# A change to a kernel

A Trainium2 kernel in Tile. Each change is traced through the code before it is run; then its result is given, and at the end why.

## The inputs

From the reference program:

~~~python
D_MODEL = 1024
BATCH = 1
SEQ = 256
DEPTH = 4
N_MIXERS = 3
N_GDN = (DEPTH + 2) // 3
N_SB = (DEPTH + 1) // 3
N_DSA = DEPTH // 3
D_FF = 2816
NORM_EPS = 1e-6
ROPE_THETA = 500000.0
Q_BLOCK = 128
GDN_HEADS = 8
GDN_HEAD_DIM = 128
GDN_DIM = GDN_HEADS * GDN_HEAD_DIM
GDN_CONV = 4
GDN_CHUNK = 64
GDN_IN = 4 * GDN_DIM + 2 * GDN_HEADS
SB_HEADS = 8
SB_HEAD_DIM = 128
SB_DIM = SB_HEADS * SB_HEAD_DIM
DSA_HEADS = 8
DSA_Q_RANK = 384
DSA_KV_RANK = 256
DSA_ROPE_DIM = 32
DSA_NOPE_DIM = 96
DSA_QK_DIM = DSA_ROPE_DIM + DSA_NOPE_DIM
DSA_V_DIM = 128
DSA_IDX_HEADS = 8
DSA_IDX_DIM = 64
DSA_TOPK_MAX = 256
DSA_IN = DSA_Q_RANK + DSA_KV_RANK + DSA_ROPE_DIM + DSA_IDX_DIM + DSA_IDX_HEADS
DEPTH_2 = 2
GRID_W = 64
CTX_LEN = 256
HEAD_DIM = 64
NA_HEADS = D_MODEL // 2 // HEAD_DIM
NA_WIN_ROWS = 8
NA_WIN_COLS = 16
DIFF_HEAD_DIM = 64
DIFF_V_DIM = 2 * DIFF_HEAD_DIM
DIFF_HEADS = D_MODEL // 2 // DIFF_V_DIM
NA_WIDTH = NA_HEADS * HEAD_DIM
DIFF_V_WIDTH = DIFF_HEADS * DIFF_V_DIM
def setup_inputs(seed=0):
    out = dict(first_inputs(seed))
    for name, value in second_inputs(seed + 1).items():
        if name != "x":
            out[name + "_2"] = value
    return out
def setup_inputs(seed=0):
    import zlib
    import numpy as np
    out = dict(_drawn_inputs(seed))
    spreads = {}
    factors = {'dsa_ckv_norm': 7.393, 'na_rpb_2': 5.021}
    for name, (base, spread) in spreads.items():
        noise = np.random.default_rng([zlib.crc32(name.encode()), seed]).standard_normal(out[name].shape)
        drawn = base * np.exp(spread * noise) if base else spread * noise
        out[name] = jnp.asarray(drawn.astype(out[name].dtype))
    for name, factor in factors.items():
        out[name] = (out[name] * factor).astype(out[name].dtype)
    return out
~~~

## The kernel

This version passes the check below. Parts that the changes do not touch are left out, as marked.

~~~python
import math
from contextlib import ExitStack
import numpy as np
import concourse.bass as bass
import concourse.tile as tile
from concourse import mybir
F32 = mybir.dt.float32
F32R = mybir.dt.float32r
BF16 = mybir.dt.bfloat16
I32 = mybir.dt.int32
U8 = mybir.dt.uint8
AF = mybir.ActivationFunctionType
ALU = mybir.AluOpType
AX = mybir.AxisListType
PSUM = bass.MemoryType.PSUM
DRAM = bass.MemoryType.DRAM
P = 128
D = 1024
FF = 2816
NF = FF // 256
# ... lines 21 to 25 left out
class Net:
    def __init__(self, tc, es, a):
        self.tc, self.nc, self.a = tc, tc.nc, a
        pool = lambda name, **k: es.enter_context(tc.tile_pool(name=name, bufs=1, **k))
        self.cp = pool("const")
        self.wp = pool("weights")
        self.sp = pool("work")
        self.pp = pool("psum", space=PSUM)
        self.dp = pool("dram", space=DRAM)
        nc = self.nc
        self.x = [self.cp.tile([P, D], F32, tag=f"x{m}", name=f"x{m}") for m in range(2)]
        self.ident = self.cp.tile([P, P], F32, tag="ident", name="ident")
        self.ones = self.cp.tile([P, P], F32, tag="ones", name="ones")
        nc.sync.dma_start(self.ident, a["c_ident"])
        nc.gpsimd.memset(self.ones, 1.0)
    def ps(self, tag, name=None):
        return self.pp.tile([P, 512], F32, tag=tag, name=name or tag, bufs=4 if tag == "acc" else 2)
    def t1(self, name, dt=F32):
        return self.sp.tile([P, 256], dt, tag="t1", name=name, bufs=6)
    def t2(self, name, dt=F32):
        return self.sp.tile([P, 512], dt, tag="t2", name=name, bufs=6)
    def m8(self, name, dt=F32):
        return self.sp.tile([P, 2048], dt, tag="m8", name=name, bufs=8)
    def small(self, name, n=16, dt=F32, bufs=2):
        if n <= 32:
            return self.sp.tile([P, 32], dt, tag="sm", name=name, bufs=40)[:, :n]
        return self.sp.tile([P, n], dt, tag=name, name=name, bufs=bufs)
    def cst(self, name):
        return self.sp.tile([P, 512], F32, tag="cst", name=name, bufs=1)
    def bcast(self, row, name):
        t = self.sp.tile([P, D], F32, tag="bc", name=name, bufs=4)
        self.nc.sync.dma_start(t, row.partition_broadcast(P))
        return t
    def rsqrt(self, y, v, name="rsq"):
        nc = self.nc.vector
        n = v.shape[1]
        t = self.small(name + "t", 16)[:, :n]
        h = self.small(name + "h", 16)[:, :n]
# ... lines 64 to 71 stand in the diff
        sq = self.sp.tile([P, D], BF16, tag="t2", name="sq", bufs=6)
        st = self.small(f"st{m}", 4)
        nc.scalar.activation(sq, x, AF.Square, accum_out=st[:, 0:1])
        nc.vector.tensor_scalar(st[:, 1:2], st[:, 0:1], 1.0 / D, EPS, op0=ALU.mult, op1=ALU.add)
        self.rsqrt(st[:, 2:3], st[:, 1:2], f"rs{m}")
        return st[:, 2:3]
    def split(self, hi, lo, src):
        self.nc.scalar.copy(hi, src)
        self.nc.vector.tensor_sub(lo, src, hi.bitcast(F32))
    def to_feature(self, src, hi, lo, k0, m):
        p = self.ps("tr")
        for k in range(4):
            self.nc.tensor.transpose(p[:, k * P:(k + 1) * P], src[:, k * P:(k + 1) * P], self.ident)
        ms = slice(m * P, (m + 1) * P)
        self.split(hi[:, k0:k0 + 4, ms], lo[:, k0:k0 + 4, ms], p.rearrange("p (k t) -> p k t", k=4))
    def xtiles(self):
        return (self.sp.tile([P, 8, 256], F32R, tag="xTh", name="xTh", bufs=1),
                self.sp.tile([P, 8, 256], F32R, tag="xTl", name="xTl", bufs=1))
    def norm(self, x, g, shift=None, defer=False, out=None):
# ... lines 91 to 93 left out
        for m in range(2):
            if not defer:
                rs.append(self.rstd(x[m], m))
            for n in range(2):
                sl = slice(n * 512, (n + 1) * 512)
# ... lines 99 to 111 left out
        raw = self.wp.tile([P, 2048], F32, tag="wraw", name="wraw", bufs=3)
        hi = self.wp.tile([P, 2048], F32R, tag="whi", name="whi", bufs=3)
# ... lines 114 to 119 left out
        mm = self.nc.tensor.matmul
        (ah, al), (bh, bl) = lhs, rhs
        mm(p, ah, bh, start=start, stop=False)
        mm(p, ah, bl, start=False, stop=False)
        mm(p, al, bh, start=False, stop=stop)
    def load_k(self, src, nk, cw, kpg):
        out = []
        for k0 in range(0, nk, kpg):
            kn = min(kpg, nk - k0)
            h, l = self.weights(src(k0, kn), kn, cw)
            out += [(h[:, k], l[:, k]) for k in range(kn)]
        return out
    def proj(self, x, src, nk, cw, evac, kpg=4, tag="acc", tiles=range(2)):
# ... lines 133 to 140 left out
    def proj_t(self, x, src, nk, cw, evac, kpg=4, tag="acc", sub=P):
        w = self.load_k(src, nk, cw, kpg)
        xh, xl = x
        for c in range(0, cw // sub):
            if c % 2 == 0:
                bank = self.ps(tag)
            p = bank[:sub, (c % 2) * 256:(c % 2 + 1) * 256]
            for k in range(nk):
                h, l = w[k]
                cs = slice(c * sub, (c + 1) * sub)
                self.mm3t(p, (h[:, cs], l[:, cs]), (xh[:, k, :], xl[:, k, :]), k == 0, k == nk - 1)
            evac(c, p)
    def mm3t(self, p, w, x, start, stop):
        mm = self.nc.tensor.matmul
        (wh, wl), (xh, xl) = w, x
        mm(p, wh, xh, start=start, stop=False)
        mm(p, wh, xl, start=False, stop=False)
        mm(p, wl, xh, start=False, stop=stop)
    def add_out(self, x, w_out, oh, ol, gate=None):
        nc = self.nc
        for n in range(2):
            sl = slice(n * 512, (n + 1) * 512)
            def evac(m, p):
                if gate is not None:
                    t = self.t2("og")
                    nc.vector.tensor_mul(t, p, gate[:, sl])
                    nc.vector.tensor_add(x[m][:, sl], t, x[m][:, sl])
                else:
                    nc.vector.tensor_add(x[m][:, sl], p, x[m][:, sl])
# ... lines 170 to 172 left out
        for kg in range(2):
# ... lines 174 to 181 left out
        p = self.ps("gu")
# ... lines 183 to 191 left out
    def ffn(self, x, wgu, wd, g, shift=None, gate=None):
        nc, mm = self.nc, self.nc.tensor.matmul
        defer = shift is None
        xh, xl, rs = self.norm(x, g, shift, defer)
        def gate_up(f):
            w = self.gu_weights(wgu, f)
            pt = self.ps("tr")
            for m in range(2):
                h = self.hidden((xh, xl), w, m, rs[m] if defer else None)
                for j in range(2):
                    o = j * 256 + m * P
                    nc.tensor.transpose(pt[:, o:o + P], h[:, j * P:(j + 1) * P], self.ident)
            hh, hl = self.t2("hh", F32R), self.t2("hl", F32R)
            self.split(hh, hl, pt)
            return hh, hl
        acc = [[self.ps("acc") for n in range(2)] for m in range(2)]
        def down(f, hT):
            hh, hl = hT
            h, l = self.weights(wd[f], 2, 1024)
            for m in range(2):
                for n in range(2):
                    ns = slice(n * 512, (n + 1) * 512)
                    for k in range(2):
                        ms = slice(k * 256 + m * P, k * 256 + (m + 1) * P)
                        self.mm3(acc[m][n], (hh[:, ms], hl[:, ms]), (h[:, k, ns], l[:, k, ns]),
                                 f == 0 and k == 0, f == NF - 1 and k == 1)
# ... lines 218 to 223 stand in the diff
        down(NF - 1, prev)
        for m in range(2):
            for n in range(2):
                sl = slice(n * 512, (n + 1) * 512)
                if gate is None:
                    nc.vector.scalar_tensor_tensor(x[m][:, sl], acc[m][n], 0.5, x[m][:, sl], op0=ALU.mult, op1=ALU.add)
                else:
                    t = self.t2("fg")
                    nc.vector.scalar_tensor_tensor(t, acc[m][n], 0.5, gate[:, sl], op0=ALU.mult, op1=ALU.mult)
                    nc.vector.tensor_add(x[m][:, sl], t, x[m][:, sl])
    def gdn(self, j, g):
        nc, mm, a = self.nc, self.nc.tensor.matmul, self.a
        v_ = nc.vector
        H = 8
        w_in = a["gdn_w_zba"][j]
        x = self.norm(self.x, g)[:2]
        cst = self.cst("gdn_cst")
        nc.gpsimd.dma_start(cst[:, :2 * P], a["c_gdn"])
        utri, madd, ng, cw = cst[:, :P], cst[:, P:2 * P], cst[:, 2 * P:3 * P], cst[:, 3 * P:3 * P + 96]
        msk = self.sp.tile([P, 6 * P], U8, tag="msk", name="gdn_msk", bufs=1)
        mf = self.m8("mskf")[:, :6 * P]
        nc.gpsimd.dma_start(mf, a["c_gdn_mask"])
        nc.gpsimd.tensor_copy(msk, mf)
        nc.gpsimd.dma_start(cw, a["gdn_conv"][j])
        cw = cw.rearrange("p (t w) -> p t w", w=4)
        par = self.small("gpar", 16, bufs=1)
        nc.gpsimd.dma_start(par[:, 0:8], a["gdn_dt_bias"][j].partition_broadcast(P))
        nc.gpsimd.dma_start(par[:, 8:16], a["gdn_a_log"][j].partition_broadcast(P))
# ... lines 252 to 258 stand in the diff
                    nc.scalar.activation(sz[:, m, c0:1024], p[:, :330], AF.Silu)
# ... lines 260 to 268 stand in the diff
        hb = lambda c: c[:, None, :].to_broadcast([P, 2, H])
        b, t = col("g_b"), col("g_t")
        v_.tensor_copy(two(b), ba[:, :, 0:8])
        v_.tensor_add(two(t), ba[:, :, 8:16], hb(par[:, 0:8]))
        nea = self.small("g_ea", 8)
        nc.scalar.activation(nea, par[:, 8:16], AF.Exp)
        ab, e = self.small("g_ab", 32), self.small("g_e", 32)
        v_.scalar_tensor_tensor(ab[:, :16], b, -1.0, b, op0=ALU.mult, op1=ALU.max)
        v_.scalar_tensor_tensor(ab[:, 16:], t, -1.0, t, op0=ALU.mult, op1=ALU.max)
        nc.scalar.activation(e, ab, AF.Exp, scale=-1.0)
        beta, d = col("g_beta"), col("g_d")
        v_.tensor_scalar(d, e[:, :16], 1.0, None, op0=ALU.add)
# ... lines 281 to 285 left out
        v_.tensor_scalar(s, ea, 2.0, None, op0=ALU.add)
# ... lines 287 to 292 left out
        v_.scalar_tensor_tensor(q, q, 1.0, s, op0=ALU.add, op1=ALU.mult)
        v_.tensor_scalar(t, t, 0.0, None, op0=ALU.max)
        v_.scalar_tensor_tensor(t, q, 2.0, t, op0=ALU.mult, op1=ALU.add)
        gg = col("g_g")
        v_.scalar_tensor_tensor(two(gg), two(t), -1.0, hb(nea), op0=ALU.mult, op1=ALU.mult)
        p = self.ps("tr")
# ... lines 299 to 304 left out
        for h in range(H):
            if h % 4 == 0:
                dec.append(self.m8("dec")[:, :1536].rearrange("p (h i) -> p h i", h=4))
            if h % 2 == 0:
                p = self.ps("tr")
            for m in range(2):
                o = (h % 2) * 256 + m * P
                c = m * 8 + h
                mm(p[:, o:o + P], gg[:, c:c + 1].to_broadcast([P, P]), utri, start=True, stop=True)
            if h % 2 == 1:
                tm = self.t2("tm")
                v_.tensor_add(tm.rearrange("p (q i) -> p q i", q=4), p.rearrange("p (q i) -> p q i", q=4),
                              madd[:, None, :].to_broadcast([P, 4, P]))
                for hh in (h - 1, h):
                    o = (hh % 2) * 256
                    dh = dec[-1][:, hh % 4]
                    nc.scalar.activation(dh[:, :P], tm[:, o:o + P], AF.Exp, bias=ngl[:, hh:hh + 1])
# ... lines 322 to 369 stand in the diff
            for c in range(4):
                dh = dec[hg][:, c]
                p = self.ps("acc")
                mm(p, qk[:, c, 0, :P], qk[:, c].rearrange("p c t -> p (c t)"), start=True, stop=True)
                v_.scalar_tensor_tensor(ua0[hg][:, c], p.rearrange("p (c i) -> p c i", c=2), nb[:, c:c + 1],
                                        dh[:, None, :256].to_broadcast([P, 2, 256]), op0=ALU.mult, op1=ALU.mult)
                if c % 2 == 0:
                    p1 = self.ps("acc")
                pp = p1[:, (c % 2) * 256:(c % 2 + 1) * 256].rearrange("p (c i) -> p c i", c=2)
# ... lines 379 to 440 stand in the diff
        for hg in range(2):
# ... lines 442 to 450 stand in the diff
                mm(hp(p, h), ua0[hg][:, h % 4, 0, P:], hp(w0, h), start=True, stop=True)
            r1 = self.t2("r1")
# ... lines 453 to 459 stand in the diff
                for h in hn:
                    mm(hp(p, h), ua0[hg][:, h % 4, 1, m * P:(m + 1) * P], hp(w0, h), start=True, stop=m == 0)
                    if m:
                        mm(hp(p, h), ua1[:, h, 1, :], hp(w1, h), start=False, stop=True)
                v_.tensor_tensor(o[:, m, sl].rearrange("p (h d) -> p h d", h=4), p.rearrange("p (h d) -> p h d", h=4),
                                 nsq[:, m * 8 + hg * 4:m * 8 + hg * 4 + 4, None].to_broadcast([P, 4, P]), op=ALU.mult)
        oh, ol = self.xtiles()
        for m in range(2):
            sq = self.sp.tile([P, D], F32, tag="bc", name="osq", bufs=4)
            nc.gpsimd.tensor_tensor(sq, o[:, m], o[:, m], op=ALU.mult)
            ss, rr = self.small("o_ss", 8), self.small("o_r", 8)
            ov = o[:, m].rearrange("p (h d) -> p h d", h=H)
            v_.tensor_reduce(ss, sq.rearrange("p (h d) -> p h d", h=H), AX.X, ALU.add)
            v_.tensor_scalar(ss, ss, 1.0 / P, EPS, op0=ALU.mult, op1=ALU.add)
            self.rsqrt(rr, ss, "ors")
            nc.gpsimd.tensor_tensor(sz[:, m], sz[:, m], o[:, m], op=ALU.mult)
            v_.tensor_tensor(ov, sz[:, m].rearrange("p (h d) -> p h d", h=H), rr[:, :, None].to_broadcast([P, H, P]), op=ALU.mult)
# ... lines 477 to 482 stand in the diff
        scale = P ** -0.5
        x = self.norm(self.x, g)[:2]
        cst = self.cst("sb_cst")
        nc.gpsimd.dma_start(cst[:, :3 * P], a["c_sb"])
        later, madd, mone = cst[:, :P], cst[:, P:2 * P], cst[:, 2 * P:3 * P]
        src = lambda c: lambda k0, kn: a["sb_w_in"][j, c, k0 // 4]
# ... lines 489 to 491 left out
        def to_sbuf(t, h0):
            def evac(c, p):
                nc.scalar.copy(t[:, h0 + c], p)
            return evac
        for n in range(2):
            self.proj_t(x, src(2 + n), 8, 512, to_sbuf(k, n * 4))
            self.proj_t(x, src(n), 8, 512, to_sbuf(q, n * 4))
        for n in range(2):
            def evac(m, p):
                v_.tensor_copy(v[:, m, n * 512:(n + 1) * 512], p)
            self.proj(x, src(4 + n), 8, 512, evac)
        oh, ol = self.xtiles()
        for h in range(8):
            z = self.ps("acc")
# ... lines 506 to 520 left out
            s = self.ps("acc")
# ... lines 522 to 526 left out
            p = self.ps("tr")[:, :256]
            hs = slice(h * P, (h + 1) * P)
# ... lines 529 to 532 left out
    def rope(self, out1, out2, x1, x2, cos, sin, shape, tmp):
        nc = self.nc
        t1, t2 = tmp
        nc.vector.tensor_mul(t1, x1, cos)
        nc.gpsimd.tensor_tensor(t2, x2, sin, op=ALU.mult)
        nc.vector.tensor_sub(out1, t1, t2)
        nc.vector.tensor_mul(t1, x2, cos)
        nc.gpsimd.tensor_tensor(t2, x1, sin, op=ALU.mult)
        nc.vector.tensor_add(out2, t1, t2)
    def transposed(self, src, n, evac, tag="tr"):
# ... lines 543 to 546 left out
    def dsa(self, j, g):
        nc, mm, a = self.nc, self.nc.tensor.matmul, self.a
        v_ = nc.vector
        H = 8
        cst = self.cst("dsa_cst")
# ... lines 552 to 556 left out
        gn = self.sp.tile([P, D], F32, tag="bc", name="dsa_g", bufs=4)
        for o, n, name in ((0, 384, "dsa_cq_norm"), (384, 256, "dsa_ckv_norm"), (640, 64, "dsa_kidx_norm")):
            nc.gpsimd.dma_start(gn[:, o:o + n], a[name][j].partition_broadcast(P))
        inv = self.small("dsa_inv", 3, bufs=1)
# ... lines 561 to 565 left out
        for c0 in (0, 372):
            def evac(m, p):
                nc.scalar.activation(pj[:, m, c0:c0 + 372], p, AF.Copy, scale=rs[m])
# ... lines 569 to 599 left out
            p = self.ps("tr")
# ... lines 601 to 604 left out
            p = self.ps("tr")
# ... lines 606 to 643 left out
                    bank = self.ps("acc")
# ... lines 645 to 662 left out
        for n in range(2):
            def evac_q(m, p):
                hs = slice(4 * n, 4 * n + 4)
# ... lines 666 to 689 left out
        scale = P ** -0.5
        for h in range(H):
            bank = self.ps("acc")
            pT = self.ps("tr")
# ... lines 694 to 702 left out
            pt = self.t2("pt")
            nc.scalar.copy(pt[:, :256], pT[:, :256])
            v_.tensor_copy(pt[:, 384:], pT[:, 384:])
            p = self.ps("acc")[:, :256]
            hs = slice(h * P, (h + 1) * P)
            mm(p, v[:, 0, hs], pt[:, :256], start=True, stop=False)
            mm(p[:, P:], v[:, 1, hs], pt[:, 384:], start=False, stop=True)
            self.split(oh[:, h], ol[:, h], p)
        return oh, ol
    def softmax(self, s, normalize=True):
        nc = self.nc
        st = self.small("smx", 4, bufs=6)
        nc.vector.tensor_reduce(st[:, 0:1], s, AX.X, ALU.max, negate=True)
        nc.scalar.activation(s, s, AF.Exp, bias=st[:, 0:1], accum_out=st[:, 1:2])
        nc.vector.reciprocal(st[:, 2:3], st[:, 1:2])
        if normalize:
            nc.vector.tensor_scalar(s, s, st[:, 2:3], None, op0=ALU.mult)
# ... lines 720 to 753 stand in the diff
        g = self.bcast(self.a["norm_g_2"][i, n], "mg")
        s = self.mod_row(i, 3 * n + 1, ctx)
        self.nc.vector.scalar_tensor_tensor(g, s, 1.0, g, op0=ALU.add, op1=ALU.mult)
        return g, self.mod_row(i, 3 * n, ctx)
    def ctx_ffn_up(self):
        nc, a = self.nc, self.a
        cx = [self.sp.tile([P, D], F32, tag="bc", name="cx", bufs=4) for m in range(2)]
        xt = (self.m8("cxh", F32R).rearrange("p (k t) -> p k t", k=8),
              self.m8("cxl", F32R).rearrange("p (k t) -> p k t", k=8))
        self.hid = self.dp.tile([NF, P, 512], F32, tag="hid", name="hid", bufs=1)
        for m in range(2):
            nc.sync.dma_start(cx[m], a["ctx_2"][m * P:(m + 1) * P])
            r = self.rstd(cx[m], m)
            nc.vector.tensor_scalar(cx[m], cx[m], r, None, op0=ALU.mult)
        gs = self.small("cgs", 24, bufs=1).rearrange("p (r k) -> p r k", r=3)
        nc.gpsimd.dma_start(gs[:, 0], a["norm_g_2"][0, 0].rearrange("(k p) -> p k", p=P))
        nc.gpsimd.dma_start(gs[:, 1], self.mod[0][1, D:2 * D].rearrange("(k p) -> p k", p=P))
        nc.gpsimd.dma_start(gs[:, 2], self.mod[0][1, 0:D].rearrange("(k p) -> p k", p=P))
        nc.vector.scalar_tensor_tensor(gs[:, 0], gs[:, 1], 1.0, gs[:, 0], op0=ALU.add, op1=ALU.mult)
        for k in range(8):
            p = self.ps("tr")[:, :256]
            for m in range(2):
                nc.tensor.transpose(p[:, m * P:(m + 1) * P], cx[m][:, k * P:(k + 1) * P], self.ident)
            t = self.t1("cxm")
            nc.vector.tensor_scalar(t, p, gs[:, 0, k:k + 1], gs[:, 2, k:k + 1], op0=ALU.mult, op1=ALU.add)
            self.split(xt[0][:, k], xt[1][:, k], t)
        return xt
    def ctx_up_chunk(self, xt, f):
        nc = self.nc
        w = self.gu_weights(self.a["ffn_gu_2"][0, 0], f)
        pt = self.ps("tr")
        for m in range(2):
            h = self.hidden(xt, w, m, None)
            for j in range(2):
                o = j * 256 + m * P
                nc.tensor.transpose(pt[:, o:o + P], h[:, j * P:(j + 1) * P], self.ident)
        t = self.t2("chid")
        nc.scalar.copy(t, pt)
        nc.gpsimd.dma_start(self.hid[f], t)
    def ctx_down(self, n):
        nc, a = self.nc, self.a
        if n == 0:
            self.cnew = self.dp.tile([256, D], F32, tag="cnew", name="cnew", bufs=1)
        sl = slice(n * 512, (n + 1) * 512)
        acc = [self.ps("gu") for m in range(2)]
        for f2 in range(0, NF, 2):
            fn = min(2, NF - f2)
            h, l = self.weights(a["ffn_down_ctx"][n, :, 2 * f2:2 * f2 + 2 * fn], 2 * fn, 512)
            for f in range(f2, f2 + fn):
                t = self.t2("chid")
                nc.gpsimd.dma_start(t, self.hid[f])
                hh, hl = self.t2("hh", F32R), self.t2("hl", F32R)
                self.split(hh, hl, t)
                for k in range(2):
                    for m in range(2):
                        ms = slice(k * 256 + m * P, k * 256 + (m + 1) * P)
                        kk = (f - f2) * 2 + k
                        self.mm3(acc[m], (hh[:, ms], hl[:, ms]), (h[:, kk], l[:, kk]),
                                 f == 0 and k == 0, f == NF - 1 and k == 1)
        gate = self.t2("cgate")
        nc.gpsimd.dma_start(gate, self.mod[0][1, 2 * D + n * 512:2 * D + (n + 1) * 512].partition_broadcast(P))
        for m in range(2):
            c = self.t2("cres")
            nc.gpsimd.dma_start(c, a["ctx_2"][m * P:(m + 1) * P, sl])
            t = self.t2("cy")
            nc.vector.scalar_tensor_tensor(t, acc[m], 0.5, gate, op0=ALU.mult, op1=ALU.mult)
            nc.vector.tensor_add(t, t, c)
            nc.gpsimd.dma_start(self.cnew[m * P:(m + 1) * P, sl], t)
    def attend(self, j):
        nc, mm, a = self.nc, self.nc.tensor.matmul, self.a
        v_ = nc.vector
# ... lines 825 to 828 left out
        ct = (self.m8("cxh", F32R).rearrange("p (k t) -> p k t", k=8),
              self.m8("cxl", F32R).rearrange("p (k t) -> p k t", k=8))
# ... lines 831 to 833 left out
        lv = self.t1("lamv")
# ... lines 835 to 843 left out
        cst = self.cst("att_cst")
# ... lines 845 to 860 left out
        src = lambda c: lambda k0, kn: a["attn_w_in_2"][j, c, k0 // 4]
# ... lines 862 to 867 left out
            def evac(m, p):
                r = self.t2("rot")
                pv = p.rearrange("p (h f c) -> p h f c", h=8, c=2)
                rv = r.rearrange("p (h f c) -> p h f c", h=8, c=2)
                c, s = (rot[:, m, None, i].to_broadcast([P, 8, 32]) for i in range(2))
                u = self.t1("rotu").rearrange("p (h f) -> p h f", h=8)
                v_.tensor_tensor(rv[:, :, :, 0], pv[:, :, :, 0], c, op=ALU.mult)
                v_.tensor_tensor(u, pv[:, :, :, 1], s, op=ALU.mult)
                nc.gpsimd.tensor_tensor(rv[:, :, :, 0], rv[:, :, :, 0], u, op=ALU.subtract)
                u = self.t1("rotu").rearrange("p (h f) -> p h f", h=8)
                v_.tensor_tensor(rv[:, :, :, 1], pv[:, :, :, 0], s, op=ALU.mult)
                v_.tensor_tensor(u, pv[:, :, :, 1], c, op=ALU.mult)
                nc.gpsimd.tensor_tensor(rv[:, :, :, 1], rv[:, :, :, 1], u, op=ALU.add)
                self.transposed(r, 4, lambda p: nc.scalar.copy(t[:, :, m * P:(m + 1) * P], p.rearrange("p (c t) -> p c t", c=4)))
# ... lines 882 to 892 left out
                            bank = self.ps("acc")
# ... lines 894 to 901 left out
                        p = self.ps("acc")
# ... lines 903 to 914 left out
        scale = 64 ** -0.5
        def weights_t(s, m, pt):
            p = self.ps("tr")
# ... lines 918 to 920 left out
        for hp in range(4):
            bank = self.ps("acc")
            for hh in range(2):
                h, o = 2 * hp + hh, 64 * hh
                pt = self.sp.tile([P, D], F32, tag="bc", name="pT", bufs=4).rearrange("p (c t) -> p c t", c=4)
                for m in range(2):
                    p = self.ps("acc")
# ... lines 928 to 942 left out
                    p = self.ps("acc")
# ... lines 944 to 953 left out
                p = self.ps("tr")
# ... lines 955 to 957 left out
                p = self.ps("acc")[:, :P]
# ... lines 959 to 961 left out
        for m in range(2):
            od = ods[m]
            ov = od.rearrange("p (h d) -> p h d", h=4)
            sq = self.t2("odsq")
            nc.gpsimd.tensor_tensor(sq, od, od, op=ALU.mult)
            ss, rr = self.small("od_ss", 4), self.small("od_r", 4)
# ... lines 968 to 974 left out
    def conv_mix(self, j, g, shift):
        nc, a = self.nc, self.a
        v_ = nc.vector
        x = self.norm(self.x, g, shift)[:2]
        cw = self.small("cmw", 24, bufs=1)
        nc.gpsimd.dma_start(cw, a["conv_w_2"][j])
        cw = cw.rearrange("p (t w) -> p t w", w=3)
        oh = self.m8("cmh", F32R).rearrange("p (k t) -> p k t", k=8)
        ol = self.m8("cml", F32R).rearrange("p (k t) -> p k t", k=8)
        src = lambda c: lambda k0, kn: a["conv_w_in_2"][j, c, k0 // 4]
        for n in range(2):
# ... lines 986 to 989 left out
            def evac_h(c, p):
                u, v, ct = cg[:, c], vv[:, c], n * 4 + c
# ... lines 992 to 1000 left out
            self.proj_t(x, src(n), 8, 512, evac_b)
        return oh, ol
    def final(self, g, out):
        nc = self.nc
        for m in range(2):
            r = self.rstd(self.x[m], m)
            for n in range(2):
                sl = slice(n * 512, (n + 1) * 512)
                t = self.t2("fin")
                nc.vector.scalar_tensor_tensor(t, self.x[m][:, sl], r, g[:, sl], op0=ALU.mult, op1=ALU.mult)
                nc.sync.dma_start(out[m * P:(m + 1) * P, sl], t)
    def run(self, out, stop=None):
        nc, a = self.nc, self.a
        for m in range(2):
# ... lines 1015 to 1023 stand in the diff
        n = 0
        def done():
            nonlocal n
            n += 1
            if n == stop:
                for m in range(2):
# ... lines 1030 to 1042 stand in the diff
            self.ffn(self.x, a["ffn2_gu"][i], a["ffn2_w_down"][i], self.bcast(a["ffn2_norm"][i], "g"))
            if done():
                return
# ... lines 1046 to 1051 left out
        for i in range(2):
            for s in range(3):
# ... lines 1054 to 1062 left out
                    q = s // 2
                    self.ffn(self.x, a["ffn_gu_2"][i, q], a["ffn_w_down_2"][i, q], *self.mod_norm(i, s),
                             gate=self.mod_row(i, 3 * s + 2))
# ... lines 1066 to 1083 stand in the diff
def _gate_up(gate, up):
    f = lambda w: w.reshape(2, 4, P, NF, 256).transpose(3, 0, 2, 1, 4)
    return np.stack([f(gate), f(up)], axis=3)
def _layout(i):
    each = lambda w, f: np.stack([f(x) for x in w])
    b512 = lambda w: each(w, lambda x: _blocks(x, 512, 4))
    down = lambda w: w.reshape(NF, 2, P, D).transpose(0, 2, 1, 3)
# ... lines 1091 to 1095 left out
    for n in ("mix_norm", "final_norm", "gdn_dt_bias", "gdn_a_log", "gdn_norm", "dsa_w_in", "dsa_cq_norm", "dsa_ckv_norm",
              "dsa_kidx_norm", "dsa_w_uq", "dsa_w_qidx", "dsa_w_uk", "dsa_w_uv", "mod_b_2", "norm_g_2", "diff_lambda_2",
# ... lines 1098 to 1116 left out
def _constants():
# ... lines 1118 to 1130 left out
    def inv(theta, r):
        return (f(theta) ** (-np.arange(r // 2, dtype=f) * f(2.0 / r))).astype(f)
    t = np.arange(256)
    rope = np.concatenate(table(t, inv(500000.0, 32)) + table(t, inv(500000.0, 16)), axis=1)
# ... lines 1135 to 1140 left out
    st = np.clip(q - 8, 0, 48)
    cm = np.where((k >= st) & (k < st + 16), 0.0, NEG)
    out["c_colmask"] = np.concatenate([cm, cm], axis=0)
    return {n: np.ascontiguousarray(v, dtype=f) for n, v in out.items()}
def build(shapes, stop=None):
    import concourse.bacc as bacc
# ... lines 1147 to 1153 stand in the diff
    from concourse.bass_utils import run_bass_kernel_spmd
    arrays = {n: np.ascontiguousarray(v) for n, v in _layout({k: np.asarray(v) for k, v in inputs.items()}).items()}
    arrays.update(_constants())
    nc = build({n: (v.shape, v.dtype) for n, v in arrays.items()})
    r = run_bass_kernel_spmd(nc, [{f"in_{n}": v for n, v in arrays.items()}], core_ids=[0])
    return r.results[0]["out_0"].reshape(1, 256, D)
~~~

## The check

Each version is built for the chip and then run in the instruction-level simulator with its race detector on. The run must end, and the outputs must be finite and agree with the reference within bounds. A version can fail by a data race, a semaphore race, a deadlock, NaN or inf, wrong values, a read of memory that it has not written, or a refusal by the build. The simulator fills memory that was never written with NaN and refuses most reads of bytes that still belong to an earlier tile. Tile gives a tile its slot at its first write; tiles of one tag take their slots in the order in which the code first writes them, while other ready work may be reordered; a deadlock over slots is found when the kernel is built.

## Change 1, to the kernel above

~~~diff
--- before.py
+++ after.py
@@ -64,8 +64,11 @@
         nc.tensor_scalar(y.bitcast(I32), v.bitcast(I32), -0.5, 1597463007.0, op0=ALU.mult, op1=ALU.add)
         nc.tensor_scalar(h, v, -0.5, None, op0=ALU.mult)
         for _ in range(3):
-            nc.tensor_mul(t, y, y)
-            nc.tensor_mul(t, t, h)
+            if n == 1:
+                nc.scalar_tensor_tensor(t, y, y, h, op0=ALU.mult, op1=ALU.mult)
+            else:
+                nc.tensor_mul(t, y, y)
+                nc.tensor_mul(t, t, h)
             nc.scalar_tensor_tensor(y, t, 1.5, y, op0=ALU.add, op1=ALU.mult)
     def rstd(self, x, m):
         nc = self.nc
@@ -218,6 +221,7 @@
         prev = None
         for f in range(NF):
             cur = gate_up(f)
+            next(self.mod_steps, None)
             if prev is not None:
                 down(f - 1, prev)
             prev = cur
@@ -252,7 +256,7 @@
         nc.gpsimd.dma_start(ng, a["gdn_norm"][j].partition_broadcast(P))
         sz = self.m8("sz").rearrange("p (m n) -> p m n", m=2)
         ba = self.small("ba", 32).rearrange("p (m n) -> p m n", m=2)
-        for c0, w in ((0, 348), (348, 346), (694, 346)):
+        def project_z(c0, w):
             def evac(m, p):
                 if c0 == 694:
                     v_.tensor_copy(ba[:, m], p[:, 330:346])
@@ -260,9 +264,7 @@
                 else:
                     nc.scalar.activation(sz[:, m, c0:c0 + w], p, AF.Silu)
             self.proj(x, lambda k0, kn: dense_2d(w_in, k0, kn, c0, w), 8, w, evac)
-        for m in range(2):
-            szv = sz[:, m].rearrange("p (h d) -> p h d", h=H)
-            nc.gpsimd.tensor_tensor(szv, szv, ng[:, None, :].to_broadcast([P, H, P]), op=ALU.mult)
+        project_z(694, 346)
         def col(name):
             return self.small(name, 16)
         two = lambda t: t.rearrange("p (m h) -> p m h", m=2)
@@ -322,48 +324,39 @@
                     nc.scalar.activation(dh[:, P:2 * P], p[:, o + P:o + 2 * P], AF.Exp, bias=ngl[:, 16 + hh:17 + hh])
                     nc.scalar.activation(dh[:, 2 * P:], tm[:, o + P:o + 2 * P], AF.Exp, bias=ngl[:, 8 + hh:9 + hh])
         vt = self.m8("vt").rearrange("p (m n) -> p m n", m=2)
-        ua0 = []
+        ua0, ST = [], []
         ua1 = self.m8("ua1").rearrange("p (h c i) -> p h c i", h=H, c=2)
-        nsq = self.small("nsq", 16)
+        nsq, rin = self.small("nsq", 16), self.small("g_ri", 16)
+        def conv(kind, hg, out):
+            def evac(c, p):
+                ct = kind * 8 + hg * 4 + c
+                acc = self.t1("cacc")
+                nc.scalar.activation(acc, p, AF.Copy, scale=cw[:, ct, 3:4])
+                for sh in (1, 2, 3):
+                    v_.scalar_tensor_tensor(acc[:, sh:], p[:, :256 - sh], cw[:, ct, 3 - sh:4 - sh], acc[:, sh:],
+                                            op0=ALU.mult, op1=ALU.add)
+                out(c, acc)
+            self.proj_t(x, lambda k0, kn: a["gdn_w_qkv"][j, kind * 2 + hg, k0 // 4], 8, 512, evac)
         for hg in range(2):
             qk = self.m8("qk").rearrange("p (h c t) -> p h c t", h=4, c=2)
             ss = self.ps("tr", "ss")
-            pv = None
-            vts = []
-            def conv(kind):
-                def evac(c, p):
-                    ct = kind * 8 + hg * 4 + c
-                    acc = self.t1("cacc")
-                    nc.scalar.activation(acc, p, AF.Copy, scale=cw[:, ct, 3:4])
-                    for sh in (1, 2, 3):
-                        v_.scalar_tensor_tensor(acc[:, sh:], p[:, :256 - sh], cw[:, ct, 3 - sh:4 - sh], acc[:, sh:],
-                                                op0=ALU.mult, op1=ALU.add)
-                    if kind == 2:
-                        vc = self.t1("vc")
-                        nc.scalar.activation(vc, acc, AF.Silu)
-                        for m in range(2):
-                            nc.tensor.transpose(pv[m][:, c * P:(c + 1) * P], vc[:, m * P:(m + 1) * P], self.ident)
-                        return
+            for kind in (1, 0):
+                def out(c, acc):
                     o = qk[:, c, 1 - kind]
                     nc.scalar.activation(o, acc, AF.Silu)
                     sq = self.t1("sqt")
-                    nc.gpsimd.tensor_tensor(sq, o, o, op=ALU.mult)
+                    nc.scalar.activation(sq, o, AF.Square)
                     for m in range(2):
                         cc = kind * 8 + m * 4 + c
                         mm(ss[:, cc:cc + 1], sq[:, m * P:(m + 1) * P], self.ones[:, 0:1], start=True, stop=True)
-                return evac
-            def project(kind):
-                self.proj_t(x, lambda k0, kn: a["gdn_w_qkv"][j, kind * 2 + hg, k0 // 4], 8, 512, conv(kind))
-            project(1)
-            project(0)
+                conv(kind, hg, out)
             sv, r = self.small("g_sv", 16), self.small("g_r", 16)
             v_.tensor_scalar(sv, ss[:, :16], EPS, None, op0=ALU.add)
             self.rsqrt(r, sv, "grs")
             hs = slice(hg * 4, hg * 4 + 4)
-            nb, rinv = self.small("g_nb", 8), self.small("g_ri", 8)
-            nsv = two(nsq)[:, :, hs]
-            v_.tensor_scalar(nsv, two(r[:, :8]), -(P ** -0.5), None, op0=ALU.mult)
-            v_.tensor_mul(rinv, sv[:, 8:], r[:, 8:])
+            nb = self.small("g_nb", 8)
+            v_.tensor_scalar(two(nsq)[:, :, hs], two(r[:, :8]), -(P ** -0.5), None, op0=ALU.mult)
+            v_.tensor_tensor(two(rin)[:, :, hs], two(sv[:, 8:]), two(r[:, 8:]), op=ALU.mult)
             v_.tensor_mul(nb, r[:, 8:], r[:, 8:])
             v_.scalar_tensor_tensor(two(nb), two(nb), -1.0, two(beta)[:, :, hs], op0=ALU.mult, op1=ALU.mult)
             ua0.append(self.m8("ua0").rearrange("p (h c i) -> p h c i", h=4, c=2))
@@ -379,62 +372,24 @@
                 mm(pp, qk[:, c, 0, P:], qk[:, c, :, P:], start=True, stop=True)
                 v_.scalar_tensor_tensor(ua1[:, hg * 4 + c], pp, nb[:, 4 + c:5 + c],
                                         dh[:, None, 256:].to_broadcast([P, 2, P]), op0=ALU.mult, op1=ALU.mult)
+            ST.append(self.gdn_inverse(hg, ua0[hg], ua1[:, hs], msk))
+        for hg in range(2):
             pv = [self.ps("acc", f"pv{m}") for m in range(2)]
-            project(2)
+            def out(c, acc):
+                vc = self.t1("vc")
+                nc.scalar.activation(vc, acc, AF.Silu)
+                for m in range(2):
+                    nc.tensor.transpose(pv[m][:, c * P:(c + 1) * P], vc[:, m * P:(m + 1) * P], self.ident)
+            conv(2, hg, out)
             for m in range(2):
                 v_.tensor_tensor(vt[:, m, hg * 512:(hg + 1) * 512].rearrange("p (h d) -> p h d", h=4),
                                  pv[m].rearrange("p (h d) -> p h d", h=4),
-                                 rinv[:, m * 4:m * 4 + 4, None].to_broadcast([P, 4, P]), op=ALU.mult)
-        U = lambda t, h: ua0[h // 4][:, h % 4, 0, :P] if t == 0 else ua1[:, h, 0, :]
-        su = self.dp.tile([P, 2, H, P], F32, tag="su", name="su", bufs=1)
-        for hg in range(2):
-            nc.scalar.dma_start(su[:, 0, hg * 4:hg * 4 + 4], ua0[hg][:, :, 0, :P])
-        nc.scalar.dma_start(su[:, 1], ua1[:, :, 0, :])
-        bl = self.t1("bl").rearrange("p (j i) -> p j i", j=16)
-        flat = su.rearrange("j t h i -> j (t h) i")
-        for blk in range(8):
-            nc.scalar.dma_start(bl[blk * 16:(blk + 1) * 16],
-                                flat[blk * 16:(blk + 1) * 16, :, blk * 16:(blk + 1) * 16].rearrange("j t i -> t j i"))
-        T16, S16, pr = self.t1("T16"), self.t1("S16"), self.t1("pr16")
-        T16 = T16.rearrange("p (i c) -> p i c", i=16)
-        nc.gpsimd.memset(T16, 0.0)
-        for i in range(16):
-            nc.gpsimd.memset(T16[:, i, i:i + 1], 1.0)
-        for i in range(1, 16):
-            pv_ = pr[:, :i * i].rearrange("p (c j) -> p c j", c=i)
-            v_.tensor_tensor(pv_, T16[:, 0:i, 0:i].rearrange("p j c -> p c j"),
-                             bl[:, 0:i, i:i + 1].rearrange("p j o -> p o j").to_broadcast([P, i, i]), op=ALU.mult)
-            v_.tensor_reduce(T16[:, i, 0:i], pv_, AX.X, ALU.add)
-        S16 = S16.rearrange("p (i c) -> p i c", i=16)
-        v_.tensor_copy(S16, T16.rearrange("p i c -> p c i"))
-        S = self.m8("S").rearrange("p (h i) -> p h i", h=16)
-        T = self.m8("T").rearrange("p (h i) -> p h i", h=16)
-        for full, scr, src in ((S, self.scr[0], S16), (T, self.scr[1], T16)):
-            for blk in range(8):
-                bs = slice(blk * 16, (blk + 1) * 16)
-                nc.scalar.dma_start(scr[bs, :, bs].rearrange("i t c -> t i c"), src[bs])
-            nc.scalar.dma_start(full, scr)
-        mb = msk.rearrange("p (l i) -> p l i", l=6)
-        for lv in range(3):
-            for q in range(4):
-                qs = slice(q * 4, q * 4 + 4)
-                four = lambda t: t.rearrange("p (h i) -> p h i", h=4)
-                bc = lambda c: mb[:, c:c + 1, :].to_broadcast([P, 4, P])
-                p = self.ps("acc")
-                for h in range(4):
-                    th = q * 4 + h
-                    mm(p[:, h * P:(h + 1) * P], U(th // 8, th % 8), T[:, th], start=True, stop=True)
-                x1 = self.t2("x1")
-                nc.scalar.copy(x1, p)
-                ps_ = self.ps("acc")
-                for h in range(4):
-                    mm(ps_[:, h * P:(h + 1) * P], x1[:, h * P:(h + 1) * P], S[:, q * 4 + h], start=True, stop=True)
-                if lv < 2:
-                    pt = self.ps("acc")
-                    for h in range(4):
-                        mm(pt[:, h * P:(h + 1) * P], S[:, q * 4 + h], x1[:, h * P:(h + 1) * P], start=True, stop=True)
-                    v_.copy_predicated(T[:, qs], bc(3 + lv), four(pt))
-                v_.copy_predicated(S[:, qs], bc(lv), four(ps_))
+                                 rin[:, m * 8 + hg * 4:m * 8 + hg * 4 + 4, None].to_broadcast([P, 4, P]), op=ALU.mult)
+        project_z(0, 348)
+        project_z(348, 346)
+        for m in range(2):
+            szv = sz[:, m].rearrange("p (h d) -> p h d", h=H)
+            nc.gpsimd.tensor_tensor(szv, szv, ng[:, None, :].to_broadcast([P, H, P]), op=ALU.mult)
         w = self.m8("gw").rearrange("p (m n) -> p m n", m=2)
         o = self.m8("go").rearrange("p (m n) -> p m n", m=2)
         hp = lambda t, h: t[:, (h % 4) * P:(h % 4 + 1) * P]
@@ -442,9 +397,10 @@
             hn = range(hg * 4, hg * 4 + 4)
             sl = slice(hg * 512, (hg + 1) * 512)
             w0, w1 = w[:, 0, sl], w[:, 1, sl]
+            S = ST[hg]
             p = self.ps("acc")
             for h in hn:
-                mm(hp(p, h), S[:, h], vt[:, 0, h * P:(h + 1) * P], start=True, stop=True)
+                mm(hp(p, h), S[:, 0, h % 4], vt[:, 0, h * P:(h + 1) * P], start=True, stop=True)
             nc.scalar.copy(w0, p)
             p = self.ps("acc")
             for h in hn:
@@ -453,7 +409,7 @@
             v_.tensor_add(r1, p, vt[:, 1, sl])
             p = self.ps("acc")
             for h in hn:
-                mm(hp(p, h), S[:, 8 + h], hp(r1, h), start=True, stop=True)
+                mm(hp(p, h), S[:, 1, h % 4], hp(r1, h), start=True, stop=True)
             nc.scalar.copy(w1, p)
             for m in range(2):
                 p = self.ps("acc")
@@ -477,6 +433,53 @@
             for n in range(2):
                 self.to_feature(o[:, m, n * 512:(n + 1) * 512], oh, ol, 4 * n, m)
         return oh, ol
+    def gdn_inverse(self, hg, ua0, ua1, msk):
+        nc, mm, v_ = self.nc, self.nc.tensor.matmul, self.nc.vector
+        U = lambda th: ua0[:, th % 4, 0, :P] if th < 4 else ua1[:, th % 4, 0, :]
+        scr = self.scr[hg]
+        def blocks(t):
+            return bass.AP(tensor=t.tensor, offset=t.offset, ap=[[16 * 129, 64], [P, 16], [1, 16]])
+        rows = lambda t: t[:, :P].rearrange("t j i -> j t i")
+        q = nc.gpsimd
+        q.dma_start(scr[0][0:4, :P].rearrange("t j i -> j t i"), ua0[:, :, 0, :P])
+        q.dma_start(scr[0][4:8, :P].rearrange("t j i -> j t i"), ua1[:, :, 0, :])
+        bl, T16, S16, pr = (self.t1(n)[:64].rearrange("p (i c) -> p i c", i=16) for n in ("bl", "T16", "S16", "pr16"))
+        q.dma_start(bl, blocks(scr[0]))
+        nc.gpsimd.memset(T16, 0.0)
+        nc.gpsimd.memset(T16.rearrange("p i c -> p (i c)")[:, 0:256:17], 1.0)
+        for i in range(1, 16):
+            pv = pr.rearrange("p i c -> p (i c)")[:, :i * i].rearrange("p (c j) -> p c j", c=i)
+            v_.tensor_tensor(pv, T16[:, 0:i, 0:i].rearrange("p j c -> p c j"),
+                             bl[:, 0:i, i:i + 1].rearrange("p j o -> p o j").to_broadcast([64, i, i]), op=ALU.mult)
+            v_.tensor_reduce(T16[:, i, 0:i], pv, AX.X, ALU.add)
+        v_.tensor_copy(S16, T16.rearrange("p i c -> p c i"))
+        st = self.m8("ST").rearrange("p (s t h i) -> p s t h i", s=2, t=2, h=4)
+        S, T = st[:, 0], st[:, 1]
+        q.dma_start(blocks(scr[2]), T16)
+        q.dma_start(T.rearrange("p t h i -> p (t h) i"), rows(scr[2]))
+        q.dma_start(blocks(scr[1]), S16)
+        q.dma_start(S.rearrange("p t h i -> p (t h) i"), rows(scr[1]))
+        mb = msk.rearrange("p (l i) -> p l i", l=6)
+        four = lambda t: t.rearrange("p (h i) -> p h i", h=4)
+        bc = lambda c: mb[:, c:c + 1, :].to_broadcast([P, 4, P])
+        hp = lambda t, h: t[:, h * P:(h + 1) * P]
+        for lv in range(3):
+            for t in range(2):
+                p = self.ps("acc")
+                for h in range(4):
+                    mm(hp(p, h), U(t * 4 + h), T[:, t, h], start=True, stop=True)
+                x1 = self.t2("x1")
+                nc.scalar.copy(x1, p)
+                p = self.ps("acc")
+                for h in range(4):
+                    mm(hp(p, h), hp(x1, h), S[:, t, h], start=True, stop=True)
+                if lv < 2:
+                    pt = self.ps("acc")
+                    for h in range(4):
+                        mm(hp(pt, h), S[:, t, h], hp(x1, h), start=True, stop=True)
+                    v_.copy_predicated(T[:, t], bc(3 + lv), four(pt))
+                v_.copy_predicated(S[:, t], bc(lv), four(p))
+        return S
     def stick(self, j, g):
         nc, mm, a = self.nc, self.nc.tensor.matmul, self.a
         v_ = nc.vector
@@ -720,34 +723,43 @@
         return st[:, 2:3]
     def mod_start(self):
         nc, a = self.nc, self.a
-        cv = self.small("cvec", 16, bufs=1)
-        nc.sync.dma_start(cv, a["c_vec"])
-        nc.scalar.activation(cv, cv, AF.Silu)
-        st = self.cp.tile([P, 8, P], F32R, tag="cstat", name="cstat")
-        nc.gpsimd.memset(st.bitcast(F32), 0.0)
-        src = cv.rearrange("p (k r) -> p k r", r=2)
-        self.split(st[:, :, 0:2], st[:, :, 2:4], src)
-        self.cstat = st
-        self.mraw = [self.dp.tile([4, 9 * D], F32, tag=f"mraw{i}", name=f"mraw{i}", bufs=1) for i in range(2)]
+        self.cv = self.cp.tile([P, 16], F32, tag="cvec", name="cvec")
+        nc.sync.dma_start(self.cv, a["c_vec"])
+        nc.scalar.activation(self.cv, self.cv, AF.Silu)
+        self.onesr = self.cp.tile([P, P], F32R, tag="onesr", name="onesr")
+        nc.vector.tensor_copy(self.onesr, self.ones)
         self.mod = [self.dp.tile([2, 9 * D], F32, tag=f"mod{i}", name=f"mod{i}", bufs=1) for i in range(2)]
-    def mod_chunk(self, i, n):
-        nc, mm = self.nc, self.nc.tensor.matmul
-        w = self.load_k(lambda k0, kn: self.a["mod_w_2"][i, n, k0 // 4], 8, 512, 4)
-        p = self.ps("gu")
-        for k in range(8):
-            mm(p, self.cstat[:, k, :], w[k][0], start=k == 0, stop=False)
-            mm(p, self.cstat[:, k, :], w[k][1], start=False, stop=k == 7)
-        r = self.t2("mrow")
-        nc.vector.tensor_copy(r[:4], p[:4])
-        nc.gpsimd.dma_start(self.mraw[i][:, n * 512:(n + 1) * 512], r[:4])
-    def mod_end(self, i):
-        nc = self.nc
-        t = self.t2("mfin")[:, :360].rearrange("p (r f) -> p r f", r=5)
-        nc.gpsimd.dma_start(t[:, :4], self.mraw[i].rearrange("r (p f) -> p r f", p=P))
-        nc.gpsimd.dma_start(t[:, 4], self.a["mod_b_2"][i].rearrange("(p f) -> p f", p=P))
-        nc.vector.tensor_add(t[:, 0:2], t[:, 0:2], t[:, 2:4])
-        nc.vector.tensor_add(t[:, 0:2], t[:, 0:2], t[:, 4:5].to_broadcast([P, 2, 72]))
-        nc.gpsimd.dma_start(self.mod[i].rearrange("r (p f) -> p r f", p=P), t[:, 0:2])
+        self.mod_steps = self.mod_work()
+    def mod_work(self):
+        nc, a, mm = self.nc, self.a, self.nc.tensor.matmul
+        for i in range(2):
+            for n in range(18):
+                rows = (0, 1) if i == 0 and n < 10 else (0,)
+                cs = slice(n * 512, (n + 1) * 512)
+                acc = self.m8("macc").rearrange("p (r n) -> p r n", n=512)
+                for r in rows:
+                    nc.gpsimd.memset(acc[:, r], 0.0)
+                    nc.sync.dma_start(acc[0:1, r], a["mod_b_2"][i:i + 1, cs])
+                for kg in range(2):
+                    w = self.m8("mraw").rearrange("p (k n) -> p k n", k=4)
+                    nc.sync.dma_start(w, a["mod_w_2"][i, n, kg])
+                    for r in rows:
+                        for k in range(4):
+                            c = (kg * 4 + k) * 2 + r
+                            nc.vector.scalar_tensor_tensor(acc[:, r], w[:, k], self.cv[:, c:c + 1], acc[:, r],
+                                                           op0=ALU.mult, op1=ALU.add)
+                    if kg == 0:
+                        yield
+                for r in rows:
+                    h, l = self.t2("mh", F32R), self.t2("ml", F32R)
+                    self.split(h, l, acc[:, r])
+                    p = self.ps("tr")
+                    mm(p, self.onesr, h, start=True, stop=False)
+                    mm(p, self.onesr, l, start=False, stop=True)
+                    o = self.t2("mo")
+                    nc.scalar.copy(o[:1], p[:1])
+                    nc.gpsimd.dma_start(self.mod[i][r:r + 1, cs], o[:1])
+                yield
     def mod_row(self, i, n, ctx=0):
         return self.bcast(self.mod[i][ctx, n * D:(n + 1) * D], f"m{n}")
     def mod_norm(self, i, n, ctx=0):
@@ -1015,9 +1027,11 @@
             nc.sync.dma_start(self.x[m], a["x"][m * P:(m + 1) * P])
         zero = self.m8("zero")
         nc.gpsimd.memset(zero, 0.0)
-        self.scr = [self.dp.tile([P, 16, P], F32, tag=f"scr{i}", name=f"scr{i}", bufs=1) for i in range(2)]
+        self.scr = [[self.dp.tile([8, P + 1, P], F32, tag=f"scr{i}{n}", name=f"scr{i}{n}", bufs=1) for n in range(3)]
+                    for i in range(2)]
         for t in self.scr:
-            nc.gpsimd.dma_start(t.rearrange("p h i -> p (h i)"), zero)
+            for n in (1, 2):
+                nc.gpsimd.dma_start(t[n][:, :P].rearrange("t j i -> j t i"), zero[:, :D].rearrange("p (t i) -> p t i", t=8))
         self.steps(out, stop)
     def steps(self, out, stop):
         a = self.a
@@ -1030,13 +1044,14 @@
                     self.nc.sync.dma_start(out[m * P:(m + 1) * P], self.x[m])
             return n == stop
         self.mod_start()
+        self.rest = self.fillers()
         for i in range(4):
             kind, j = i % 3, i // 3
             self.ffn(self.x, a["ffn1_gu"][i], a["ffn1_w_down"][i], self.bcast(a["ffn1_norm"][i], "g"))
             if done():
                 return
             o = (self.gdn, self.stick, self.dsa)[kind](j, self.bcast(a["mix_norm"][i], "g"))
-            self.fill(i)
+            self.fill((4, 4, 3, 2)[i])
             self.add_out(self.x, (a["gdn_w_out"], a["sb_w_out"], a["dsa_w_out"])[kind][j], *o)
             if done():
                 return
@@ -1066,18 +1081,17 @@
                 if done():
                     return
         self.final(self.bcast(a["final_g_2"], "g"), out)
-    def fill(self, i):
-        if i < 2:
-            for n in range(18):
-                self.mod_chunk(i, n)
-            self.mod_end(i)
-        elif i == 2:
-            xt = self.ctx_ffn_up()
-            for f in range(NF):
-                self.ctx_up_chunk(xt, f)
-        else:
-            for n in range(2):
-                self.ctx_down(n)
+    def fillers(self):
+        xt = self.ctx_ffn_up()
+        for f in range(NF):
+            self.ctx_up_chunk(xt, f)
+            yield
+        for n in range(2):
+            self.ctx_down(n)
+            yield
+    def fill(self, n):
+        for _ in range(n):
+            next(self.rest, None)
 def _blocks(w, cw, kn):
     K, N = w.shape
     return w.reshape(K // (P * kn), kn, P, N // cw, cw).transpose(3, 0, 2, 1, 4)
@@ -1147,7 +1161,7 @@
     nc = bacc.Bacc("TRN2", target_bir_lowering=False, num_devices=1)
     a = {n: nc.dram_tensor(f"in_{n}", s, mybir.dt.from_np(t), kind="ExternalInput").ap() for n, (s, t) in shapes.items()}
     out = nc.dram_tensor("out_0", (256, D), F32, kind="ExternalOutput").ap()
-    with tile.TileContext(nc) as tc, ExitStack() as es:
+    with tile.TileContext(nc, schedule_with_timeline_sim=True) as tc, ExitStack() as es:
         Net(tc, es, a).run(out, stop)
     return nc
 def kernel(**inputs):
~~~

### Trace

1. The diff, hunk by hunk.
 - `rsqrt`: for n == 1, one `scalar_tensor_tensor` replaces two multiplies; tags "sm".
 - `ffn`: `next(self.mod_steps, None)` in each of NF = 11 trips.
 - `gdn` head: z columns 694.. are projected first, 0..693 later; `sz` (tag m8).
 - `gdn` middle: `conv` is shared, `ST` list added, `rin` is one [P,16] tile, squares move to ScalarE.
 - `gdn` tail of the loop: one `gdn_inverse` per hg, then the V convolution, the z projections and the gate product.
 - Output loop: `S = ST[hg]`, index [:, t, h % 4].
 - `gdn_inverse`: new; t1 tiles at 64 partitions, DRAM `scr[hg][0..2]`, one m8 tile "ST".
 - Modulation: generator `mod_work`, m8 tiles "macc" and "mraw", t2 "mh", "ml", "mo", PSUM tag "tr".
 - `run`: six `scr` tiles [8,129,128], two per hg zeroed.
 - `steps`, `fill`, `fillers`: a generator consumed 4, 4, 3, 2.
 - `build`: `schedule_with_timeline_sim=True`.

2. `rsqrt`: (y*y)*h with y as a [P,1] pointer scalar and two SBUF inputs. y is `st[:, 2:3]`, h is [P,1]. All start at partition 0, and the product is t = -0.5·v·y², as before. Same-engine dependencies are tracked by Tile. It closes.

3. DRAM blocks: `ap=[[16 * 129, 64], [P, 16], [1, 16]]` over [8,129,128]. The head stride is 129·128 = 16512 = 8·2064, and 16·129 = 2064 = 16 rows plus 16 columns. So entry 8t+b lands on diagonal block b of head t. The last element is 63·2064 + 15·128 + 15 = 131967, below 132096. The pad row 128 is never addressed: within head t the largest row is 127. The `rows` read covers bytes zeroed in `run` (n = 1, 2) plus the blocks. `scr[0]` is fully written in rows 0..127 before `blocks(scr[0])` reads it. Each of these is a tracked access if the hand-built AP keeps the tile's tensor. Both hg use separate `scr`. No unwritten byte is found.

4. T16 is a [64,16,16] view; the flat step 17 hits i·16+i for 0..15, all inside 256. For i = 1, `pv` holds 1 element; for i = 8, 64; for i = 15, 225 of 256. The recursion matches the removed one. Partitions 0..63 map to heads 0..3 of t=0, then t=1: `scr[0][0:4]` from ua0, `[4:8]` from ua1. `U(th)` uses the same order. Values agree.

5. `rin`: for hg = 0, columns m·8+0..3; for hg = 1, m·8+4..7. The read `rin[:, m * 8 + hg * 4:...+4]` matches. `sv[:, 8:]` has layout m·4+c, split by `two` into (2,4). That closes on the shapes.

6. Does context work read modulation before it is written? The first `ffn` gives 11 `next` calls. Each chunk takes two: one up to `if kg == 0: yield`, one up to the final `yield`. Calls 1..10 finish chunks 0..4; call 11 does the first half of chunk 5. `ctx_ffn_up` reads row 1, columns 0..2047, chunks 0..3: written. `rows = (0, 1)` holds for n < 10. `ctx_down` needs chunks 4 and 5 and comes in layer 3. The total is 72 calls against 88 available in eight FFNs, so every chunk is written before the second part. The fillers give 11 + 2 = 13 = 4+4+3+2. Order of values is sound.

7. What does the half-finished chunk leave behind? After call 11, `acc = self.m8("macc")` of chunk 5 has been written by memset, by the bias DMA and by four accumulations, and its kg = 1 accumulations are traced only in the next `ffn`, after `gdn` of layer 0. Its slot in tag m8 (`bufs=8`) therefore stays taken through `gdn`. The kg = 0 "mraw" is released.

8. Count of m8 in `gdn`, layer 0, in first-write order, with macc as 1.
 - "mskf" is written and released after the copy into `msk`.
 - `project_z(694, 346)` writes `sz[:, m, c0:1024]`: 2 held.
 - two "dec" tiles: 4.
 - hg = 0: qk 5, ua0 6, ua1 7. Then dec0 and qk are released: 5. "ST" of hg 0: 6.
 - hg = 1: qk 7, ua0 8. Then dec1 and qk are released: 6. "ST" of hg 1: 7.
 - V pass: vt 8.
 This reaches 8 without a stop so far.

9. The next m8 first write is "gw", by `nc.scalar.copy(w0, p)` in the output loop at hg = 0. Holders at that moment, with the read each still awaits:
 - macc: the kg = 1 `scalar_tensor_tensor` in the next FFN;
 - sz: `nc.gpsimd.tensor_tensor(sz[:, m], sz[:, m], o[:, m]...)`;
 - ua0[0]: `ua0[hg][:, h % 4, 0, P:]` multiplied with w0;
 - ua0[1]: the same at hg = 1;
 - ua1: `ua1[:, h, 1, :]`;
 - ST[0]: `S[:, 1, h % 4]` against r1, where r1 depends on w0;
 - ST[1]: the hg = 1 trip;
 - vt: `v_.tensor_add(r1, p, vt[:, 1, sl])`, again after w0.
 That is eight of eight, so gw would be the ninth.

10. Can any of them be released by reordering? Seven wait on values that come through gw. macc waits on the kg = 1 accumulations, which read a fresh "mraw", also m8. Its first write comes after gw and go in code order, and tiles of one tag are first written in that order. So mraw waits on gw, macc on mraw, gw on a slot. The cycle is closed on every schedule.

11. Does it depend on macc alone? Without it seven are held, gw is the eighth, and ST[0] frees before go is first written at `o[:, m, sl]`. So layer 3, where the 72 calls have ended, fits. Layer 0 does not, because 11 is odd.

12. Remaining places. cxh and cxl now stay in m8 from layer 0 through layer 2; the m8 use of `stick` and `dsa` is in lines left out, so nothing is claimed. `onesr` is written by VectorE as F32R from ones; both matmul operands are F32R. `acc[0:1, r]` plus zeros elsewhere, summed over partitions by ones, gives the bias once.

13. Weighing: addresses, values and modulation order hold. The slot cycle in tag m8 in layer 0 is certain and arises in scheduling, before any run. The forecast is that the build reports a deadlock over slots, with gw waiting.

Verdict before the run: it deadlocks (chance of passing: 4 in 100).

### Result

The version deadlocked.

~~~text
DeadlockException: Deadlock detected!
Tile gw_3273 (needed by I-3280, InstTensorCopy from kernel.py::404) is waiting for a slot of tag 'm8' of pool 'work' (bufs=8); all of that tag's slots are held by ST_2243, ST_2736, macc_1532, sz_1690, ua0_2180, ua0_2673, ua1_1854, vt_1853.
Tile whi_3600 (needed by I-3603, InstTensorCopy from kernel.py::82) is waiting for a slot of tag 'whi' (without tag= or offset=, a tile's tag is its name) of pool 'weights' (bufs=3); all of that tag's slots are held by whi_3516, whi_3522, whi_3594.
Tile dsa_cst_11016 (needed by I-11017, InstDMACopy from kernel.py::555) is waiting for a slot of tag 'cst' of pool 'work' (bufs=1); all of that tag's slots are held by sb_cst_6942.
Tile wraw_3749 (needed by I-3752, InstDMACopy from kernel.py::118) is waiting for a slot of tag 'wraw' (without tag= or offset=, a tile's tag is its name) of pool 'weights' (bufs=3); all of that tag's slots are held by wraw_3599, wraw_3671, wraw_3677.
If the tiles on a line above must be live at the same time, raise bufs= for their tag or give some of them another tag.
  line 1171, in kernel: nc = build({n: (v.shape, v.dtype) for n, v in arrays.items()})
  line 1164, in build: with tile.TileContext(nc, schedule_with_timeline_sim=True) as tc, ExitStack() as es:
~~~

## Trying a fix

Steps 7 to 11 found it: macc_1532 is chunk 5's half-finished accumulator. It holds the eighth m8 slot that gw_3273 needs, and its remaining accumulations need a later mraw. The repair must make the number of half-chunk steps per FFN even, so that no macc crosses into the mixer.

~~~diff
--- before.py
+++ after.py
@@ -226,4 +226,5 @@
                 down(f - 1, prev)
             prev = cur
+        next(self.mod_steps, None)
         down(NF - 1, prev)
         for m in range(2):
~~~

Twelve steps per FFN finish six whole chunks; 72 steps end with the sixth FFN, before layer 3. In layer 0 gdn seven m8 tiles are held, gw is the eighth, and ST of the first half frees a slot for go. Context rows are written earlier than needed. The main risk is hidden: cxh and cxl stay in m8 through stick and dsa, whose counts are left out. The hand-built DRAM patterns have also not been run yet. Chance of passing: 66 in 100.

The patched version passed the check.

The run confirms that twelve steps per FFN remove the slot cycle and that no second fault stops the simulated check; the patched version was not run on a chip. The patch cures the fault. It gives up only the spread of the modulation work: 72 steps now fill six FFNs, not part of a seventh. "The repair must make the number of half-chunk steps per FFN even" is too strong: a slot outside `m8` for macc would also break the cycle. The balance rests on `NF` being odd.

## Why change 1 failed

The deciding rule is given with the check: first writes within one tag follow code order, and each needs a free slot. A tile whose last use waits on a later first write of its own tag can therefore close a cycle. Before the change, modulation ran as whole chunks in `fill`, after the mixer, and held no m8 tile across `gdn`.

On a chip. The build stops while the instructions are being ordered, so no program exists and nothing reaches a chip.

The trace in hindsight. Steps 7 to 10 decided it. One count in step 7 is false: chunk 5 has `rows = (0, 1)`, so by call 11 its macc has taken eight accumulations, four per row, not four; the slot count does not depend on it. Step 12 left the m8 use of `stick` and `dsa` open because those lines are left out. Step 3 assumed that the hand-built AP stays tracked. The failing build settled neither. The patched version passed with cxh and cxl live through both mixers and with the block transfers run under the race detector, so in that version the slots sufficed and no race or unwritten read was found.

To carry over. When a generator is advanced a fixed number of times between phases, find which tiles are live at the yield where it pauses, and add them to the next phase's peak for the same tag. Check too whether their releasing work first writes a tile of that tag later in code order.
